# A change to a kernel

A Trainium2 kernel in raw Bass. Each change is traced through the code before it is run; then its result is given, and at the end why.

## The inputs

From the reference program:

~~~python
D_MODEL = 1024
BATCH = 1
SEQ = 256
DEPTH = 2
POOL_GROUPS = 4
POOL_GROUP_DIM = 64
POOL_WINDOWS = (2, 4, 8, 16)
D_POOL = POOL_GROUPS * POOL_GROUP_DIM
D_CONV = 256
CONV_WIDTH = 31
N_HEADS = 8
N_KV_HEADS = 2
HEAD_DIM = 64
D_ATTN = N_HEADS * HEAD_DIM
D_KV = N_KV_HEADS * HEAD_DIM
IDX_HEADS = 8
IDX_DIM = 64
TOPK_MAX = 256
Q_BLOCK = 128
ROPE_THETA = 10000.0
N_BRANCH = 3
IN_SIZES = (D_POOL, 2 * D_CONV, D_ATTN, D_KV, D_KV, IDX_HEADS * IDX_DIM, IDX_DIM, IDX_HEADS, N_BRANCH * D_MODEL)
D_IN = sum(IN_SIZES)
D_FF = 2816
FFN_CONV_WIDTH = 3
LN_EPS = 1e-5
DEEPNORM_ALPHA = (2 * DEPTH) ** 0.25
DEEPNORM_BETA = (8 * DEPTH) ** -0.25
DEPTH_2 = 4
GRID_W = 64
CTX_LEN = 256
N_MIXERS = 3
MIX_WIDTH = D_MODEL
A_HEADS = 16
A_KV_HEADS = 4
A_GROUP = A_HEADS // A_KV_HEADS
A_IN = A_HEADS * HEAD_DIM + 2 * A_KV_HEADS * HEAD_DIM + MIX_WIDTH
B_HEADS = MIX_WIDTH // HEAD_DIM
WIN_H = 8
WIN_W = 16
B_IN = 3 * B_HEADS * HEAD_DIM + MIX_WIDTH
C_V_DIM = 2 * HEAD_DIM
def setup_inputs(seed=0):
    out = dict(first_inputs(seed))
    for name, value in second_inputs(seed + 1).items():
        if name != "x":
            out[name + "_2"] = value
    return out
def setup_inputs(seed=0):
    import zlib
    import numpy as np
    out = dict(_drawn_inputs(seed))
    spreads = {}
    factors = {'b_in': 5.788,
     'conv_dw_b': 7.286,
     'conv_ln_g': 8.0,
     'conv_ln_b': 8.0,
     'ffn_dw_b': 6.487,
     'norm_g_2': 8.0,
     'ada_b_2': 7.906,
     'a_q_g_2': 8.0,
     'a_k_g_2': 8.0,
     'b_q_g_2': 8.0,
     'b_k_g_2': 8.0,
     'b_rpb_2': 8.0,
     'c_q_g_2': 8.0,
     'c_k_g_2': 8.0,
     'c_lam_q1_2': 64.0,
     'c_lam_k1_2': 64.0,
     'c_lam_q2_2': 7.067,
     'c_lam_k2_2': 8.0,
     'c_subln_g_2': 8.0}
    for name, (base, spread) in spreads.items():
        noise = np.random.default_rng([zlib.crc32(name.encode()), seed]).standard_normal(out[name].shape)
        drawn = base * np.exp(spread * noise) if base else spread * noise
        out[name] = __import__('jax').numpy.asarray(drawn.astype(out[name].dtype))
    for name, factor in factors.items():
        out[name] = (out[name] * factor).astype(out[name].dtype)
    return out
~~~

## The kernel

This version passes the check below. Parts that the changes do not touch are left out, as marked.

~~~python
from contextlib import ExitStack
import math
import concourse.bass as bass
import numpy as np
from concourse import mybir
P = 128
D = 1024
KC = D // P
T = 256
C = 256
N2 = T + C
DEPTH = 2
DEPTH2 = 4
HD = 64
# ... lines 15 to 18 left out
FC = D_FF // P
# ... lines 20 to 28 left out
RING = 4
# ... lines 30 to 48 left out
def const_layout():
    at, out = 0, {}
# ... lines 51 to 67 left out
    for L in range(DEPTH2):
# ... lines 69 to 74 left out
def tile_plan():
    plan, at = "", {}
    def put(name, l, kinds):
        nonlocal plan
        at[name, l] = len(plan)
# ... lines 80 to 83 left out
        at[name, l] = len(plan) - 2
# ... lines 85 to 93 left out
    for L, kind in enumerate(KINDS):
        nk = n_kv_chunks(kind)
# ... lines 96 to 105 left out
def build_program(nc, wall, consts, pos, x_in, ctx_in, nbias, y_out):
    F = mybir.dt.float32
    FR = mybir.dt.float32r
# ... lines 109 to 112 left out
    with ExitStack() as stack:
# ... lines 114 to 120 left out
        arena_at = nc.sbuf_base - 4 * 4 * KC * N2
# ... lines 122 to 131 left out
        kT = arena[:, 8192:12288].rearrange("p (k n) -> p k n", k=KC)
# ... lines 133 to 143 left out
        ff_hi = split_buffer("ff_hi", [FC, T], 4096)
        ff_lo = split_buffer("ff_lo", [FC, T], 4096 + FC * T)
        v1 = arena[:, 14336:14608]
        wi = arena[:, 14608:14624]
# ... lines 148 to 154 stand in the diff
        sc_c = sb("sc_c", [P, 2 * KC])
        th_c = sb("th_c", [P, 2 * KC])
        ada = sb("ada", [P, DEPTH2, 24, 2])
# ... lines 158 to 164 stand in the diff
        scratch = sb("scratch", [P, 4 * N2])
        eb = scratch[:, 0:2 * N2].rearrange("p (a n) -> p a n", a=2)
        osb = scratch[:, 2 * N2:4 * N2].rearrange("p (a t n) -> p a t n", a=2, t=4)
        o1 = scratch[:, 2 * N2:4 * N2].rearrange("p (a n) -> p a n", a=2)
        zt = sb("zt", [P, 2, N2]); zh = sb("zh", [P, 2, N2]); zs = sb("zs", [P, 2, N2])
# ... lines 170 to 176 stand in the diff
        upool = r1f[:, 1100:1100 + 2 * (16 + T)].rearrange("p (j t) -> p j t", j=2)
        ypool, yconv, oT1 = d1[:, 0:2, :], d1[:, 2:4, :], d1[:, 4:8, :]
        pmix = zs[:, :, 0:T]
        ptmp = zh[:, :, 0:272]
        score = eb[:, 0, 0:384]; amask = eb[:, 1, 0:384]
        relu = raw[:, :, 0:384]
        e1 = shf[:, :, 0:384]
        yev = pt
        mev = rot
        fst = d1[:, 0:6, :]
# ... lines 187 to 206 left out
        def cc(name, i=0, n=1):
            o, _ = CL[name]
            return cst[:, o + i:o + i + n]
# ... lines 210 to 213 left out
        names = """ss_used pads consts_in pos_in x_in ctx_in bias_in0 bias_in1 bias_in2 bias_in3 out_done
            hi_ready split_done h_hi_ready h_full h_ctx ada_gate gated_split bank_read act_step dve_step pool_step dve_setup pool_setup rope_args rope_tab c_tanh c_ready half_ready
            mean_ready centred squared var_ready var_read sq_summed rstd_ready normed h_ready r_ready x2_ready x2_sq ada_evac ada_row ada_col
            raw_ready shuffled sin_mul roped raw_used vw_evac v1_ready
            conv_ab conv_in conv_done cmean conv_centred csq cvar crstd conv_n conv_t yconv_ready
            pool_in pool_mixed pool_mm ypool_ready
# ... lines 220 to 226 stand in the diff
        def lo_parts(eng, who, last, state):
            while state["lo"] <= min(last, N_TILES - 1):
# ... lines 229 to 234 stand in the diff
                        .then_inc(slot_used[t % RING], 1)
        block = stack.enter_context(nc.Block())
        def units(kind, need_ctx):
            tiles = (0, 1, 2) if need_ctx else (0, 1)
# ... lines 239 to 244 stand in the diff
            return 4 if kind == "C" else 2
        def closes(kind, u):
            return kind != "C" or u[1] == 1
        def kbase(L):
            return sum(n_kv_chunks(KINDS[i]) for i in range(L))
        def vbase(L):
            return kbase(L)
        def rbase(L):
            return 10 * DEPTH + kbase(L) + KC * L
        def turned(R):
            return R - (kbase(2) - kbase(1) + KC if R >= rbase(2) else 0)
# ... lines 256 to 281 left out
        def _(sp):
# ... lines 283 to 287 left out
            sp.dma_start(x2[:, :, T:N2], ctx_in).then_inc(S["ctx_in"], 16)
            whole = N_TILES // RING
            with sp.Fori(1, whole) as g:
                for s in range(RING):
                    sp.wait_ge(slot_used[s], g)
                    sp.dma_start(ring[:, s, :, :], wall[g * RING + s].rearrange("p (k n) -> p k n", k=KC)).then_inc(wslot[s], 16)
            for t in range(whole * RING, N_TILES):
                sp.wait_ge(slot_used[t % RING], t // RING)
                sp.dma_start(ring[:, t % RING, :, :], wall[t].rearrange("p (k n) -> p k n", k=KC)).then_inc(wslot[t % RING], 16)
# ... lines 297 to 301 left out
        def _(pe):
            n = dict(tile=0, g=0, s=0, t=0, o=0, h=0, ada=0)
            c_vec = sc_c[:, :].rearrange("p (k v) -> p k v", v=2)
            def tile(after=0):
                t = n["tile"] + after
                if PLAN[t] == "R":
                    pe.wait_ge(wslot[t % RING], 16 * (t // RING + 1))
                    return ring[:, t % RING, :, :]
                return split_tile(t)
            def split_tile(t):
                pe.wait_ge(slot_used[t % RING], t // RING + 1)
                q = int(SPLIT_NO[t]) % SPLITS
                return w_hi[:, q, :, :], w_lo[:, q, :, :]
            def tile_done(ins):
                t = n["tile"]
                ins.then_inc(slot_used[t % RING] if PLAN[t] == "R" else S["split_done"], 1)
# ... lines 318 to 328 left out
            def chunk(rhs, N, wait=None, at=None):
# ... lines 330 to 368 left out
            def layer_norm(i, first=None):
                h = lambda k: (g_hi[:, k, :], g_lo[:, k, :])
                at = n["tile"]
# ... lines 372 to 406 left out
            def block1(l):
# ... lines 408 to 425 left out
                for i in range(NG):
                    gate = chunk(h, T)
                    u = i - ATT_LAG
                    if i < 8:
# ... lines 430 to 435 left out
                        bk = sbk[s % 2]
# ... lines 437 to 440 left out
                    if 0 <= u < 8:
# ... lines 442 to 446 left out
                        bk = sbk[s % 2]
# ... lines 448 to 537 left out
            def block2(L):
                kind, need_ctx = KINDS[L], L < DEPTH2 - 1
                nk = n_kv_chunks(kind)
                NQ = N2 if need_ctx else T
# ... lines 542 to 549 left out
                def ones_head(j):
                    pe.wait_ge(S["k_sq"], kbase(L) + j + 1)
                    if j:
                        pe.wait_ge(S["ss_used"], kbase(L) + j)
# ... lines 554 to 566 left out
                for j in range(nk):
                    run(chunk(h(N2), N2, h_wait if j == 0 else None))
                    if j:
                        ones_head(j - 1)
                def q_sums(c):
                    pe.wait_ge(S["q_sq"], L * KC + c + 1)
                    if c == 0:
                        pe.wait_ge(S["ss_used"], kbase(L) + nk)
# ... lines 575 to 579 left out
                run(chunk(h(NQ), NQ))
                ones_head(nk - 1)
                run(chunk(h(NQ), NQ))
                q_sums(0)
                us = units(kind, need_ctx)
                NU = len(us)
                def scores(c, u):
                    t, a = us[u][0], HD * us[u][1]
                    kc = c // 4 if kind == "A" else c
# ... lines 589 to 602 stand in the diff
                def to_keys(c, u):
                    U = c * NU + u
                    if kind == "C":
                        pe.wait_ge(S["comb_ready"], (c * NU + u) // 2 + 1)
                    else:
                        pe.wait_ge(S["exp_done"], ebase(L) + U + 1)
                    src = eb[:, (U // 2) % 2, :] if kind == "C" else pr[:, U % 3, :]
                    transpose_bank(lambda j: src[:, j * P:(j + 1) * P], 4)
                    turned_at[c, u] = n["t"]
                def values(c, u):
                    t, hh = us[u]
# ... lines 614 to 616 left out
                    if c == 0 and (u < 2):
                        pe.wait_ge(S["v_ready"], vbase(L) + nk)
# ... lines 619 to 631 left out
                def out_to_features(c):
                    pe.wait_ge(S["osb_ready"], L * KC + c + 1)
# ... lines 634 to 636 left out
                for c in range(KC):
# ... lines 638 to 652 left out
                    for u in range(NU):
# ... lines 654 to 656 left out
                        if past[lags] and closes(kind, us[past[lags][1]]):
                            to_keys(*past[lags])
                        if kind != "C":
                            gemm_part()
                        if past[lags + 1] and closes(kind, us[past[lags + 1][1]]):
# ... lines 662 to 668 stand in the diff
                    ada_columns()
                to_keys(*last[-1])
                values(*last[-2])
                w, out = [tile(), tile(1)], [bank(), bank()]
                def w_out_part(m):
                    for k in range(KC - 1):
                        if m == 0:
                            pe.wait_ge(S["gated_split"], L * KC + k + 1)
                        product(out[m][:, 0:NQ], w[m], k, (h_hi[:, k, 0:NQ], h_lo[:, k, 0:NQ]), k == 0, False)
# ... lines 678 to 695 left out
        def _(act):
            n = dict(tile=0, g=0, step=0, ada=0, row=0, hi=0)
            def seq(ins):
                n["step"] += 1
                ins.then_inc(S["act_step"], 1)
                act.wait_ge(S["act_step"], n["step"])
            def op(tiles=1, at=None):
                n["tile"] += tiles
                if at is not None:
                    act.wait_ge(S["split_done"], int(SPLIT_NO[at]) + 1)
                elif tiles:
                    hi_parts(n["tile"] - 1 + AHEAD)
                    t = n["tile"] - 1
                    if PLAN[t] == "R":
                        act.wait_ge(slot_used[t % RING], t // RING + 1)
# ... lines 711 to 714 left out
            def hi_parts(last):
                while n["hi"] <= min(last, N_TILES - 1):
                    t = n["hi"]
                    n["hi"] += 1
                    if PLAN[t] != "R":
                        q = int(SPLIT_NO[t])
                        act.wait_ge(wslot[t % RING], 16 * (t // RING + 1))
                        if q >= SPLITS:
                            act.wait_ge(S["split_done"], q - SPLITS + 1)
                        act.activation(w_hi[:, q % SPLITS, :, :], ring[:, t % RING, :, :], ACT.Copy).then_inc(S["hi_ready"], 1)
            def ada_row_out():
# ... lines 726 to 732 left out
                act.sem_inc(S["bank_read"], 1)
                act.sem_inc(S["ada_row"], 1)
                n["row"] += 1
            def ada_columns_out():
# ... lines 737 to 741 left out
                act.sem_inc(S["bank_read"], 1)
                act.sem_inc(S["ada_evac"], 1)
# ... lines 744 to 747 left out
            def layer_norm(i, b_name, first=True):
# ... lines 749 to 752 left out
                for m in range(KC):
                    act.wait_ge(S["centred"], i * KC + m + 1)
                    act.activation(sq8[:, m, :], d1[:, m, :], ACT.Square).then_inc(S["squared"], 1)
                act.wait_ge(S["var_ready"], i + 1)
                seq(act.activation(lnv[:, 0:T], ob[:, 0:T], ACT.Ln, bias=EPC[:, 0:1]))
                act.sem_inc(S["var_read"], 1)
                seq(act.activation(rstd[:, 0:T], lnv[:, 0:T], ACT.Exp, scale=-0.5))
                act.activation(zh[:, 0, 0:T], rstd[:, 0:T], ACT.Square).then_inc(S["rstd_ready"], 1)
                for m in range(KC):
                    act.wait_ge(S["normed"], i * KC + m + 1)
                    if first:
                        act.activation(g_hi[:, m, :], nrm(m), ACT.Identity, bias=cc(b_name, m)).then_inc(S["h_hi_ready"], 1)
                    else:
                        act.activation(x2[:, m, 0:T], d1[:, m, :], ACT.Identity, bias=cc(b_name, m)).then_inc(S["h_full"], 1)
                for _ in range(FILL[i]):
                    ada_row_out()
                if first:
                    act.wait_ge(S["h_ready"], (i + 1) * KC)
                    for m in range(KC):
                        act.activation(x2[:, m, 0:T], nrm(m), ACT.Identity, bias=cc(b_name, m)).then_inc(S["h_full"], 1)
                else:
                    ada_columns_all(FILL[i])
            def block1(l):
                layer_norm(2 * l, f"ln2_b{l - 1}" if l else "ln_in_b")
                early = n["tile"] - 2 - 4 * FILL[2 * l]
                def plain(name, j, k):
                    b = op(0, early + k) if k < 2 else op()
                    R = 10 * l + k
# ... lines 781 to 850 left out
                for m in range(KC):
# ... lines 852 to 855 left out
                    act.activation(yev[:, m % 2, :], b[:, :], ACT.Copy, scale=0.5).then_inc(S["bank_read"], 1)
# ... lines 857 to 859 left out
                    act.sem_inc(S["bank_read"], 1)
                    act.sem_inc(S["y_evac"], 1)
# ... lines 862 to 866 left out
                for j in range(FC):
                    J = l * FC + j
                    for v in range(2):
# ... lines 870 to 873 left out
                        act.activation(fst[:, e, :], b[:, 0:T], ACT.Identity, bias=cc(f"ffn_b{l}", v * FC + j),
                                       scale=cc(f"ffn_w{l}", 3 * (v * FC + j) + 2)).then_inc(S["ff_evac"], 1)
# ... lines 876 to 883 left out
            def ff_tanh(J):
# ... lines 885 to 887 left out
                act.activation(sbk[J % 2][:, 0:T], fst[:, 2 * (J % 3), :], ACT.Tanh, scale=0.5).then_inc(S["ff_tanh"], 1)
            def residual_chunk(l, which, m, tiles):
# ... lines 890 to 894 left out
                act.sem_inc(S["bank_read"], 1)
                act.sem_inc(S["mix_evac"], 1)
            def block2(L):
                kind, need_ctx = KINDS[L], L < DEPTH2 - 1
                nk = n_kv_chunks(kind)
                NQ = N2 if need_ctx else T
                us = units(kind, need_ctx)
                NU = len(us)
# ... lines 903 to 923 left out
                for m in range(KC):
                    act.wait_ge(S["h_ctx"], L * KC + m + 1)
                    act.activation(h_hi[:, m, :], h2[:, m, :], ACT.Copy).then_inc(S["h_hi_ready"], 1)
                def evac_qk(R, dst_sq, gain, signal, N):
                    b = op()
                    seq(act.activation(dst_sq, b[:, 0:N], ACT.Square))
                    if R >= 2:
                        act.wait_ge(S["raw_used"], R - 1)
                    act.activation(raw[:, R % 2, 0:N], b[:, 0:N], ACT.Identity, scale=gain).then_inc(S["raw_ready"], 1)
                    act.wait_ge(S["raw_ready"], R + 1)
                    act.sem_inc(S["bank_read"], 1)
                    act.sem_inc(signal, 1)
                def rk(j):
# ... lines 937 to 939 left out
                    if J >= 2:
                        act.wait_ge(S["roped"], rbase(L) + j - 1 if j >= 2 else rbase(L))
                    seq(act.activation(zt[:, j % 2, :], lnv, ACT.Exp, scale=-0.5))
                    act.activation(zh[:, j % 2, :], zt[:, j % 2, :], ACT.Square).then_inc(S["rk_ready"], 1)
                for j in range(nk):
                    b = op()
                    seq(act.activation(vv[:, :, j * P:(j + 1) * P], b[:, :].rearrange("p (t n) -> p t n", t=4), ACT.Copy))
                    act.sem_inc(S["bank_read"], 1)
                    act.sem_inc(S["v_ready"], 1)
                    if j == 0:
                        for _ in range(FILL_RMS[L]):
                            ada_columns_out()
                for j in range(nk):
# ... lines 953 to 960 stand in the diff
                    if Z >= 2:
                        act.wait_ge(S["zs_ready"], Z - 1)
                    act.activation(zt[:, c % 2, 0:NQ], b[:, 0:NQ], ACT.Tanh, scale=0.5)
                    seq(act.activation(zh[:, c % 2, 0:NQ], b[:, 0:NQ], ACT.Copy, scale=GS if kind == "C" else 0.5))
                    act.sem_inc(S["bank_read"], 1)
                    act.sem_inc(S["z_evac"], 1)
                turned_n = tbase(L)
                def keys(c, u):
# ... lines 969 to 971 left out
                    act.activation(pt[:, (c * NU + u) // 2 % 2, :], tb[:, :], ACT.Copy).then_inc(S["t_read"], 1)
                def output_squares(c):
                    act.wait_ge(S["osb_full"], c + 1)
                    for t in range(4):
                        ins = act.activation(sq[:, 1, t * P:(t + 1) * P], osb[:, c % 2, t, :], ACT.Square, scale=2.0 ** -32, accum_out=OSS[:, t:t + 1])
                    ins.then_inc(S["oss_ready"], 1)
                def subln(c):
                    nonlocal turned_n
                    turned_n += 1
                    act.wait_ge(S["ors_ready"], c + 1)
                    for t in range(4):
                        ins = act.activation(osb[:, c % 2, t, :], osb[:, c % 2, t, :], ACT.Copy, scale=ORS[:, t:t + 1])
                    ins.then_inc(S["osb_ready"], 1)
                OT, lags = turn_step(kind), lag(kind)
                past = [None] * 4
# ... lines 987 to 992 stand in the diff
                        if u == 0 and c:
                            evac_z(c)
                        U = ebase(L) + c * NU + u
                        i4 = U % 4
                        t, hh = us[u]
                        s = U - 8 * DEPTH + 16 * DEPTH
                        act.wait_ge(S["s_max"], U + 1)
                        dst = pr[:, (c * NU + u) % 3, :]
                        if kind == "C" and c * NU + u >= 3:
                            act.wait_ge(S["comb_ready"], (c * NU + u - 3) // 2 + 1)
                        if kind == "B" and t < 2:
                            ins = act.activation(dst, eb[:, U % 2, :], ACT.Exp, bias=NBm[:, 2 * i4:2 * i4 + 1], accum_out=SUM[:, 2 * i4:2 * i4 + 1])
                        else:
                            src = sbk[s % 2]
                            for q in range(1 if t < 2 else 2):
                                rq = RQ[:, 8 * (c % 2) + 2 * (t + q) + hh:8 * (c % 2) + 2 * (t + q) + hh + 1]
                                a, z = (0, N2) if t < 2 else (q * C, (q + 1) * C)
                                ins = act.activation(dst[:, a:z], src[:, a:z], ACT.Exp, scale=rq, bias=NBm[:, 2 * i4 + q:2 * i4 + q + 1],
                                                     accum_out=SUM[:, 2 * i4 + q:2 * i4 + q + 1])
                        ins.then_inc(S["exp_done"], 1)
                        if kind == "C":
                            past = [(c, u)] + past[:3]
                            if past[lags] and closes(kind, us[past[lags][1]]):
                                keys(*past[lags])
                            if past[lags + 1] and past[lags + 1][1] == NU - 1:
# ... lines 1018 to 1024 stand in the diff
                for _ in range(FILL_SLOT[L]):
                    ada_columns_out()
                if kind == "C":
                    keys(KC - 1, NU - 1)
# ... lines 1029 to 1031 left out
                for m in range(KC):
# ... lines 1033 to 1039 left out
                    act.sem_inc(S["bank_read"], 1)
                    act.sem_inc(S["yo_evac"], 1)
            act.wait_ge(S["rope_args"], 1)
            act.activation(cos1, d1[:, 0, :], ACT.Sin)
            act.activation(sin1, d1[:, 1, :], ACT.Sin).then_inc(S["rope_tab"], 1)
            act.wait_ge(S["lam_sum"], 1)
            act.activation(LAM[:, 2:4], LAM[:, 0:2], ACT.Exp).then_inc(S["lam_exp"], 1)
            act.activation(th_c[:, :], cw("c"), ACT.Tanh, scale=0.5).then_inc(S["c_tanh"], 1)
# ... lines 1048 to 1053 left out
        def _(dve):
# ... lines 1055 to 1057 left out
            def seq(ins):
                n["step"] += 1
                ins.then_inc(S["dve_step"], 1)
                dve.wait_ge(S["dve_step"], n["step"])
            def refine(y, y2, mean_sq, scale, eps, read=None):
# ... lines 1063 to 1065 left out
                if read:
                    dve.sem_inc(S[read], 1)
                seq(dve.scalar_tensor_tensor(y2, y2, -0.5, x, ALU.mult, ALU.mult))
                seq(dve.scalar_tensor_tensor(y, y2, 1.5, y, ALU.add, ALU.mult))
            def layer_norm(i, g_name, b_name=None):
                dve.wait_ge(S["mean_ready"], i + 1)
                for m in range(KC):
                    dve.tensor_tensor(d1[:, m, :], r1[:, m, :], st[:, 0:T], ALU.subtract).then_inc(S["centred"], 1)
# ... lines 1074 to 1084 left out
                for m in range(KC):
                    dve.scalar_tensor_tensor(nrm(m) if b_name else d1[:, m, :], d1[:, m, :], cc(g_name, m), rs, ALU.mult, ALU.mult).then_inc(S["normed"], 1)
# ... lines 1087 to 1091 left out
            def rope_start(R, N, cos, dst):
                dve.wait_ge(S["raw_ready"], R + 1)
                if turned(R) >= 2:
                    dve.wait_ge(S["sin_mul"], turned(R) - 1)
                dve.stream_shuffle(shf[:, R % 2, 0:N], raw[:, R % 2, 0:N], [(i + 16) % 32 for i in range(32)]).then_inc(S["shuffled"], 1)
                seq(dve.tensor_tensor(dst, raw[:, R % 2, 0:N], cos, ALU.mult))
                dve.sem_inc(S["raw_used"], 1)
            def rope_end(R, N, dst, scale=None):
                dve.wait_ge(S["sin_mul"], turned(R) + 1)
                ins = dve.tensor_tensor(dst, dst, rot[:, R % 2, 0:N], ALU.add)
                if scale is not None:
                    seq(ins)
                    ins = dve.tensor_tensor(dst, dst, scale, ALU.mult)
                ins.then_inc(S["roped"], 1)
# ... lines 1106 to 1108 left out
            def block1(l):
# ... lines 1110 to 1208 left out
                for half_ in range(2):
                    dve.wait_ge(S["t_ready"], n["t"] + 1)
                    seq(dve.tensor_copy(oT1[:, 2 * half_:2 * half_ + 2, :], tb[:, :].rearrange("p (c t) -> p c t", c=2)))
                    dve.sem_inc(S["t_read"], 1)
                    n["t"] += 1
                dve.sem_inc(S["oT_ready"], 1)
# ... lines 1215 to 1228 left out
                for j in range(FC):
                    J = l * FC + j
                    for v in range(2):
# ... lines 1232 to 1238 left out
                        dve.sem_inc(S["bank_read"], 1)
                        if v == 0:
                            dve.sem_inc(S["ff_conv"], 1)
# ... lines 1242 to 1247 left out
            def ff_gate(l, J, j):
# ... lines 1249 to 1255 left out
                dve.tensor_tensor(ff_lo[:, j, :], ff, ff_hi[:, j, :].bitcast(F), ALU.subtract).then_inc(S["ff_ready"], 1)
# ... lines 1257 to 1262 left out
            def block2(L):
                kind, need_ctx = KINDS[L], L < DEPTH2 - 1
                nk = n_kv_chunks(kind)
                NQ = N2 if need_ctx else T
                us = units(kind, need_ctx)
                NU = len(us)
# ... lines 1269 to 1279 left out
                for m in range(KC):
                    dve.wait_ge(S["h_hi_ready"], n["h"] * KC + m + 1)
                    dve.tensor_tensor(h_lo[:, m, :], h2[:, m, :], h_hi[:, m, :].bitcast(F), ALU.subtract).then_inc(S["h_ready"], 1)
                n["h"] += 1
                dve.wait_ge(S["ada_evac"], 6 * (L + 1))
# ... lines 1285 to 1297 stand in the diff
                    R = rbase(L) + j
                    if kind != "B":
                        rope_start(R, N2, cc("cosx", 0, N2), kT[:, j, :])
                    dve.wait_ge(S["rk_ready"], kbase(L) + j + 1)
                    refine(zt[:, j % 2, :], zh[:, j % 2, :], st[:, :], 1.0 / HD, EPS, "ss_used")
                    if kind == "B":
                        plain_qk(R, N2, kT[:, j, :], zt[:, j % 2, :])
# ... lines 1305 to 1318 stand in the diff
                    dve.tensor_scalar(RQP[:, a:a + NQ // HD], st[:, 0:NQ // HD], HD * EPS, None, ALU.add).then_inc(S["qss_read"], 1)
                def biggest(c, u):
                    U = ebase(L) + c * NU + u
                    s = U + 8 * DEPTH
                    i2 = 2 * (U % 4)
                    t, hh = us[u]
                    bk = sbk[s % 2]
# ... lines 1326 to 1329 left out
                    if kind == "B" and t < 2:
# ... lines 1331 to 1336 left out
                        if t == 1:
                            dve.sem_inc(S["nb_used"], 1)
# ... lines 1339 to 1345 left out
                def combine(c, u):
                    U = ebase(L) + c * NU + u
                    t, hh = us[u]
# ... lines 1349 to 1378 left out
                def output(c, u):
                    U = ebase(L) + c * NU + u
                    t, hh = us[u]
# ... lines 1382 to 1386 left out
                    for q in range(w):
                        tile_ = t + q
                        if kind == "C":
                            dst = osb[:, c % 2, tile_, :]
                            ins = dve.tensor_copy(dst, ob[:, q * W:(q + 1) * W])
                        else:
                            dst = osb[:, c % 2, tile_, hh * HD:(hh + 1) * HD]
# ... lines 1394 to 1398 left out
                    if u == NU - 1:
                        dve.sem_inc(S["osb_full" if kind == "C" else "osb_ready"], 1)
                def gate_out(c):
# ... lines 1402 to 1404 left out
                    seq(dve.tensor_tensor(gated[:, place(c), 0:NQ], tb[:, 0:NQ], zs[:, c % 2, 0:NQ], ALU.mult))
                    dve.sem_inc(S["t_read"], 1)
                    dve.sem_inc(S["gated_ready"], 1)
                def place(c):
                    return (c + nk) % KC
                def split_gated(c):
                    x = gated[:, place(c), 0:NQ]
                    seq(dve.tensor_copy(h_hi[:, c, 0:NQ], x))
# ... lines 1413 to 1418 stand in the diff
                n_split = 0
# ... lines 1420 to 1426 stand in the diff
                            combine(*past[1])
                        if past[lags] and closes(kind, us[past[lags][1]]):
                            group(*past[lags])
                        if past[lags + 1] and closes(kind, us[past[lags + 1][1]]):
# ... lines 1431 to 1440 stand in the diff
                                n_split += 1
                last = [(KC - 1, u) for u in range(NU) if closes(kind, us[u])]
                if kind == "C":
                    combine(*last[-1])
# ... lines 1445 to 1449 left out
                for m in range(KC):
                    dve.wait_ge(S["yo_evac"], L * KC + m + 1)
                    dve.tensor_tensor(x2[:, m, 0:NQ], x2[:, m, 0:NQ], rot[:, m % 2, 0:NQ], ALU.add).then_inc(S["x2_ready"], 1)
# ... lines 1453 to 1476 left out
            dve.sem_inc(S["rope_args"], 1)
# ... lines 1478 to 1483 left out
            dve.sem_inc(S["lam_sum"], 1)
            seq(dve.tensor_scalar(GS, cc("subln"), 0.5 * (1 - LAMBDA_INIT), None, ALU.mult))
            dve.wait_ge(S["lam_exp"], 1)
# ... lines 1487 to 1494 left out
            dve.sem_inc(S["dve_setup"], 1)
# ... lines 1496 to 1502 left out
        def _(pool):
            n = dict(step=0, lo=0)
            def seq(ins):
                n["step"] += 1
                ins.then_inc(S["pool_step"], 1)
                pool.wait_ge(S["pool_step"], n["step"])
            def sin_mul(R, N, sin):
                pool.wait_ge(S["shuffled"], turned(R) + 1)
                if R >= 2:
                    pool.wait_ge(S["roped"], R - 1)
                pool.tensor_tensor(rot[:, R % 2, 0:N], shf[:, R % 2, 0:N], sin, ALU.mult).then_inc(S["sin_mul"], 1)
            def split_to(last):
                lo_parts(pool, "P", last, n)
            def window_sums(l):
# ... lines 1517 to 1545 left out
                pool.tensor_tensor(pmix[:, 1, :], pmix[:, 1, :], u[:, 1, 16:E], ALU.subtract).then_inc(S["pool_mixed"], 1)
            def block1(l):
# ... lines 1548 to 1553 left out
                for j in range(5, 10):
                    split_to(AT["heads", l] + 12 + j - 5 + AHEAD)
                    sin_mul(10 * l + j, T, sin1)
                    pool.wait_ge(S["sin_mul"], turned(10 * l + j) + 1)
                    next(sums)
                for i in range(NG):
                    t = AT["gates", l] + i + AHEAD
                    split_to(t)
                    if i <= KC:
                        pool.wait_ge(slot_used[t % RING], t // RING + 1)
                        next(sums, None)
                for m in range(KC):
# ... lines 1566 to 1571 left out
                    pool.tensor_tensor(m_lo[:, m, :], x, m_hi[:, m, :].bitcast(F), ALU.subtract).then_inc(S["merged_ready"], 1)
                split_to(AT["down", l])
            def block2(L):
                kind, need_ctx = KINDS[L], L < DEPTH2 - 1
                nk = n_kv_chunks(kind)
                NQ = N2 if need_ctx else T
                us = units(kind, need_ctx)
                NU = len(us)
                def load_bias(head):
                    if head >= 4:
                        pool.wait_ge(S["nb_used"], head - 3)
# ... lines 1583 to 1587 left out
                for m in range(KC):
                    pool.wait_ge(S["normed"], (5 + L) * KC + m + 1)
                    pool.tensor_scalar(h2[:, m, T:N2], h2[:, m, T:N2], mod[:, m, 1:2], ada[:, L, m, 1:2], ALU.mult, ALU.add).then_inc(S["h_ctx"], 1)
# ... lines 1591 to 1599 left out
                def q_pow(c):
                    a = 8 * (c % 2)
                    w = NQ // HD
                    pool.wait_ge(S["qss_read"], L * KC + c + 1)
                    pool.tensor_tensor(RQ[:, a:a + w], RQP[:, a:a + w], PW[:, 0:w], ALU.pow).then_inc(S["rq_ready"], 1)
                def z_side(c):
                    Z = L * KC + c
                    pool.wait_ge(S["z_evac"], Z + 1)
                    if c >= 2:
# ... lines 1609 to 1615 stand in the diff
                    if kind == "C" and c:
                        subln_pow(c - 1)
                    z_side(c)
                    if kind == "B":
                        for head in (2 * c + 4, 2 * c + 5):
# ... lines 1621 to 1626 stand in the diff
                if kind == "C":
                    subln_pow(KC - 1)
                for m in range(KC):
                    split_to(AT["w_out", L] + m + AHEAD)
            def subln_pow(c):
                pool.wait_ge(S["oss_ready"], c + 1)
# ... lines 1633 to 1636 left out
                pool.tensor_tensor(ORS, ORS, OSM, ALU.mult).then_inc(S["ors_ready"], 1)
# ... lines 1638 to 1650 left out
def pack_weights(a):
# ... lines 1652 to 1657 left out
    two = np.concatenate([ROPE_ORDER, HD + ROPE_ORDER])
# ... lines 1659 to 1692 left out
    seen = {"A": 0, "B": 0, "C": 0}
    for L, kind in enumerate(KINDS):
# ... lines 1695 to 1698 left out
        nk = n_kv_chunks(kind)
# ... lines 1700 to 1751 left out
    two = np.concatenate([ROPE_ORDER, HD + ROPE_ORDER])
# ... lines 1753 to 1775 left out
    seen = {"A": 0, "B": 0, "C": 0}
    for L, kind in enumerate(KINDS):
# ... lines 1778 to 1814 left out
~~~

## The check

Each version is built for the chip and then run in the instruction-level simulator with its race detector on. The run must end, and the outputs must be finite and agree with the reference within bounds. A version can fail by a data race, a semaphore race, a deadlock, NaN or inf, wrong values, a read of memory that it has not written, or a refusal by the build. The simulator fills memory that was never written with NaN and refuses most reads of bytes that still belong to an earlier tile. The race detector takes semaphore waits and drains, with what follows from them, as order. Queue order serves between TensorE's matmuls and transposes, except in the row-tile case below; on another engine it does not order a compute instruction's write after an earlier compute instruction's read, whatever the distance. It also counts as data races, when nothing orders them, two engines on one PSUM bank and 32-partition quadrant, reads included; two matmuls from different row tiles of one tiling mode into one bank and quadrant; and two Pool instructions in which different Q7 cores both read or both write the same 16 partitions, the cores being counted from each operand's start partition. A wait on an engine's compute instruction covers its earlier compute instructions. Most reads of SBUF or PSUM bytes last written under another tensor's name are refused, padding included.

## Change 1, to the kernel above

~~~diff
--- before.py
+++ after.py
@@ -148,7 +148,9 @@
         half = arena[:, 15360:15360 + DEPTH * (4 + NG + 2)].rearrange("p (l n) -> p l n", l=DEPTH)
         cos1 = arena[:, 15872:16128]; sin1 = arena[:, 16128:16384]
         r1 = sb("r1", [P, KC, T])
+        r1_at = nc.sbuf_base - 4 * KC * T
         d1 = sb("d1", [P, KC, T])
+        d1_at = nc.sbuf_base - 4 * KC * T
         sq = sb("sq", [P, 4, N2])
         sq8 = sq[:, :, :].rearrange("p a (b t) -> p (a b) t", b=2)
         rstd = sb("rstd", [P, N2])
@@ -158,7 +160,10 @@
         mod = sb("mod", [P, KC, 2])
         raw = sb("raw", [P, 2, N2])
         shf = sb("shf", [P, 2, N2])
+        shf_at = nc.sbuf_base - 4 * 2 * N2
         rot = sb("rot", [P, 2, N2])
+        rot_at = nc.sbuf_base - 4 * 2 * N2
+        assert r1_at % 32 == d1_at % 32 == shf_at % 32 == rot_at % 32 == 0
         pt = sb("pt", [P, 2, N2])
         pr = sb("pr", [P, 3, N2])
         lnv = pr[:, 0, :]
@@ -170,7 +175,11 @@
         small = sb("small", [P, P])
         r1f = r1[:, :, :].rearrange("p k t -> p (k t)")
         nb_sb = r1f.rearrange("p (h n) -> p h n", h=4)
-        qT = d1[:, 4:8, :].rearrange("p (s a) t -> p s (a t)", s=2)
+        q_both = nc.alloc_sbuf_tensor_at("q_both", [P, 2, 2, N2], FR, offset=d1_at)
+        k_twice = nc.alloc_sbuf_tensor_at("k_twice", [P, 2, 2, N2], FR, offset=r1_at)
+        k_twice_even = nc.alloc_sbuf_tensor_at("k_twice_even", [P, 2, N2], FR, offset=shf_at)
+        k_twice_odd = nc.alloc_sbuf_tensor_at("k_twice_odd", [P, 2, N2], FR, offset=rot_at)
+        k_low = nc.alloc_sbuf_tensor_at("k_low", [P, KC, N2], FR, offset=arena_at + 4 * 8192)
         W1 = TAPS - 1 + T
         cpad = r1f[:, 0:2 * W1].rearrange("p (j t) -> p j t", j=2)
         cacc = r1f[:, 576:576 + 2 * T].rearrange("p (j t) -> p j t", j=2)
@@ -220,7 +229,8 @@
             s_ready s_relu relu_used score_ready s_max exp_done t_ready t_read o_ready o_read oT_ready
             y_evac y_gated merged_ready mix_evac mix_used ff_evac ff_conv ff_tanh ff_ready
             k_sq ss_ready rk_ready q_sq qss_ready qss_read rq_ready z_evac zs_ready gated_ready comb_ready
-            oss_ready ors_ready osb_ready osb_full nb_used v_ready k_used lam_sum lam_exp gs_ready yo_evac yo_used st_read""".split()
+            oss_ready ors_ready osb_ready osb_full nb_used v_ready k_used lam_sum lam_exp gs_ready yo_evac yo_used st_read
+            q_hi_ready q_split k_hi_ready k_split""".split()
         S = {n: sem(n) for n in names}
         wslot = [sem(f"wslot{i}") for i in range(RING)]
         slot_used = [sem(f"slot_used{i}") for i in range(RING)]
@@ -229,6 +239,7 @@
                 t = state["lo"]
                 state["lo"] += 1
                 if PLAN[t] == who:
+                    state["split"] = t
                     q = int(SPLIT_NO[t])
                     eng.wait_ge(S["hi_ready"], q + 1)
                     eng.tensor_tensor(w_lo[:, q % SPLITS, :, :], ring[:, t % RING, :, :], w_hi[:, q % SPLITS, :, :].bitcast(F), ALU.subtract)\
@@ -239,6 +250,12 @@
             if kind == "C":
                 return [(t, m) for t in tiles for m in range(2)]
             return [(t, hh) for hh in range(2) for t in tiles]
+        def k_high(kind, kc, hh):
+            if kind == "B":
+                return (k_twice_odd if kc % 2 else k_twice_even)[:, hh, :]
+            return k_twice[:, kc % 2, hh, :]
+        def q_evac_at(NU):
+            return NU // 2 - 1
         def lag(kind):
             return 2 if kind == "C" else 1
         def turn_step(kind):
@@ -589,14 +606,14 @@
                     s = n["s"]
                     wait_scores_read(pe, s - 2)
                     if u == 0:
-                        pe.wait_ge(S["roped"], rbase(L) + nk + c + 1)
+                        pe.wait_ge(S["q_split"], L * KC + c + 1)
+                        pe.wait_ge(S["k_split"], kbase(L) + (nk if kind == "A" else c + 1))
                     bk = sbk[s % 2]
-                    q = qT[a:a + HD, c % 2, :]
-                    if t < 2:
-                        ins = pe.matmul(bk[:, :], q[:, t * P:(t + 1) * P], kT[a:a + HD, kc, :], start=True, stop=True)
-                    else:
-                        pe.matmul(bk[:, 0:C], q[:, 2 * P:3 * P], kT[a:a + HD, kc, T:N2], start=True, stop=True)
-                        ins = pe.matmul(bk[:, C:2 * C], q[:, 3 * P:4 * P], kT[a:a + HD, kc, T:N2], start=True, stop=True)
+                    q = q_both[:, c % 2, us[u][1], :]
+                    kh, kl = k_high(kind, kc, us[u][1]), k_low[a:a + HD, kc, :]
+                    for tile_, to, at, w in ((t, 0, 0, N2),) if t < 2 else ((2, 0, T, C), (3, C, T, C)):
+                        pe.matmul(bk[:, to:to + w], q[:, tile_ * P:(tile_ + 1) * P], kh[:, at:at + w], start=True, stop=False)
+                        ins = pe.matmul(bk[:, to:to + w], q[a:a + HD, tile_ * P:(tile_ + 1) * P], kl[:, at:at + w], start=False, stop=True)
                     ins.then_inc(S["s_ready"], 1)
                     n["s"] += 1
                 turned_at = {}
@@ -662,7 +679,7 @@
                             values(*past[lags + 1])
                         if u == OT and c:
                             out_to_features(c - 1)
-                        if u == NU - 2 and c + 1 < KC:
+                        if u == q_evac_at(NU) + 1 and c + 1 < KC:
                             q_sums(c + 1)
                 last = [(KC - 1, u) for u in range(NU) if closes(kind, us[u])]
                 for _ in range(FILL_SLOT[L]):
@@ -953,8 +970,24 @@
                     evac_qk(rbase(L) + j, sq[:, j % 2, :], cc(f"kg{L}"), S["k_sq"], N2)
                     if j:
                         rk(j - 1)
+                def k_split_high(j):
+                    for hh in range(2):
+                        a = HD * hh
+                        for to in (0, HD):
+                            ins = act.activation(k_high(kind, j, hh)[to:to + HD, :], kT[a:a + HD, j, :], ACT.Copy)
+                    ins.then_inc(S["k_hi_ready"], 1)
+                def q_split_high(c):
+                    R = rbase(L) + nk + c
+                    if kind != "B":
+                        act.wait_ge(S["roped"], R + 1)
+                    for hh in range(2):
+                        a = HD * hh
+                        ins = act.activation(q_both[a:a + HD, c % 2, hh, 0:NQ], raw[a:a + HD, R % 2, 0:NQ], ACT.Copy)
+                    ins.then_inc(S["q_hi_ready"], 1)
                 def evac_q(c):
                     evac_qk(rbase(L) + nk + c, sq[:, 2 + c % 2, 0:NQ], cc(f"qg{L}"), S["q_sq"], NQ)
+                    if kind == "B":
+                        q_split_high(c)
                 def evac_z(c):
                     b = op()
                     Z = L * KC + c
@@ -987,6 +1020,10 @@
                 evac_q(0)
                 rk(nk - 1)
                 act.wait_ge(S["roped"], rbase(L) + nk)
+                for j in range(2 if kind == "A" else 1):
+                    k_split_high(j)
+                if kind != "B":
+                    q_split_high(0)
                 evac_z(0)
                 for c in range(KC):
                     for u in range(NU):
@@ -1018,7 +1055,11 @@
                                 output_squares(past[lags + 1][0])
                             if u == OT - 1 and c:
                                 subln(c - 1)
-                        if u == NU // 2 and c + 1 < KC:
+                        if u == 1 and kind != "A" and c + 1 < KC:
+                            k_split_high(c + 1)
+                        if u == min(q_evac_at(NU) + 2, NU - 1) and kind != "B" and c + 1 < KC:
+                            q_split_high(c + 1)
+                        if u == q_evac_at(NU) and c + 1 < KC:
                             evac_q(c + 1)
                         if c == KC - 1 and FILL_SLOT[L] and u in ((NU // 2, NU - 1) if FILL_SLOT[L] == 2 else (NU - 1,)):
                             ada_row_out()
@@ -1285,13 +1326,9 @@
                 for v in range(2):
                     dve.tensor_tensor(ada[:, L, 2 * KC:3 * KC, v], ada[:, L, 2 * KC:3 * KC, v], bias[:, 2 * KC:3 * KC], ALU.add)\
                         .then_inc(S["ada_gate"], 1)
-                def plain_qk(R, N, dst, scale=None):
+                def plain_qk(R, N, dst, scale):
                     dve.wait_ge(S["raw_ready"], R + 1)
-                    if scale is None:
-                        ins = dve.tensor_copy(dst, raw[:, R % 2, 0:N])
-                    else:
-                        ins = dve.tensor_tensor(dst, raw[:, R % 2, 0:N], scale, ALU.mult)
-                    seq(ins)
+                    seq(dve.tensor_tensor(dst, raw[:, R % 2, 0:N], scale, ALU.mult))
                     dve.sem_inc(S["roped"], 1)
                     dve.sem_inc(S["raw_used"], 1)
                 for j in range(nk):
@@ -1305,14 +1342,32 @@
                     else:
                         rope_end(R, N2, kT[:, j, :], zt[:, j % 2, :])
                 def q_start(c):
+                    R = rbase(L) + nk + c
                     if kind != "B":
-                        rope_start(rbase(L) + nk + c, NQ, cc("cosx", 0, NQ), qT[:, c % 2, 0:NQ])
+                        x = raw[:, R % 2, 0:NQ]
+                        dve.wait_ge(S["raw_ready"], R + 1)
+                        dve.wait_ge(S["sin_mul"], turned(R) - 1)
+                        dve.stream_shuffle(shf[:, R % 2, 0:NQ], x, [(i + 16) % 32 for i in range(32)]).then_inc(S["shuffled"], 1)
+                        seq(dve.tensor_tensor(x, x, cc("cosx", 0, NQ), ALU.mult))
                 def q_end(c):
-                    R, dst = rbase(L) + nk + c, qT[:, c % 2, 0:NQ]
+                    R = rbase(L) + nk + c
+                    if kind != "B":
+                        rope_end(R, NQ, raw[:, R % 2, 0:NQ])
+                def q_split_low(c):
+                    R = rbase(L) + nk + c
+                    dve.wait_ge(S["q_hi_ready"], L * KC + c + 1)
+                    for hh in range(2):
+                        a, to = HD * hh, HD * (1 - hh)
+                        ins = dve.tensor_tensor(q_both[to:to + HD, c % 2, hh, 0:NQ], raw[a:a + HD, R % 2, 0:NQ],
+                                                q_both[a:a + HD, c % 2, hh, 0:NQ].bitcast(F), ALU.subtract)
+                        if hh == 0:
+                            n["step"] += 1
+                            ins.then_inc(S["dve_step"], 1)
+                    seq(ins)
+                    dve.sem_inc(S["q_split"], 1)
+                    dve.sem_inc(S["raw_used"], 1)
                     if kind == "B":
-                        plain_qk(R, NQ, dst)
-                    else:
-                        rope_end(R, NQ, dst)
+                        dve.sem_inc(S["roped"], 1)
                 def q_rms(c):
                     a = 8 * (c % 2)
                     dve.wait_ge(S["qss_ready"], L * KC + c + 1)
@@ -1413,6 +1468,7 @@
                     dve.tensor_tensor(h_lo[:, c, 0:NQ], x, h_hi[:, c, 0:NQ].bitcast(F), ALU.subtract).then_inc(S["gated_split"], 1)
                 q_start(0)
                 q_end(0)
+                q_split_low(0)
                 q_rms(0)
                 OT, lags = turn_step(kind), lag(kind)
                 past = [None] * 4
@@ -1420,7 +1476,7 @@
                 for c in range(KC):
                     for u in range(NU):
                         biggest(c, u)
-                        if u == NU - 1 and c + 1 < KC:
+                        if u == min(q_evac_at(NU) + 2, NU - 1) and c + 1 < KC:
                             q_end(c + 1)
                         past = [(c, u)] + past[:3]
                         if kind == "C" and past[1] and closes(kind, us[past[1][1]]):
@@ -1431,10 +1487,12 @@
                             output(*past[lags + 1])
                         if u == OT and c:
                             gate_out(c - 1)
-                        if u == NU - 2 and c + 1 < KC:
+                        if u == q_evac_at(NU) + 1 and c + 1 < KC:
                             q_start(c + 1)
+                        if u == min(q_evac_at(NU) + 2, NU - 1) and c + 1 < KC:
+                            q_rms(c + 1)
                         if u == NU - 1 and c + 1 < KC:
-                            q_rms(c + 1)
+                            q_split_low(c + 1)
                         if c == KC - 1:
                             while n_split < min(2 * u + 2, KC - 1 if u >= OT else KC - 2):
                                 split_gated(n_split)
@@ -1609,7 +1667,16 @@
                         pool.wait_ge(S["gated_ready"], Z - 1)
                     seq(pool.tensor_tensor(zs[:, c % 2, 0:NQ], zt[:, c % 2, 0:NQ], zh[:, c % 2, 0:NQ], ALU.mult))
                     pool.tensor_tensor(zs[:, c % 2, 0:NQ], zs[:, c % 2, 0:NQ], zh[:, c % 2, 0:NQ], ALU.add).then_inc(S["zs_ready"], 1)
+                def k_split_low(j):
+                    pool.wait_ge(slot_used[n["split"] % RING], n["split"] // RING + 1)
+                    pool.wait_ge(S["k_hi_ready"], kbase(L) + j + 1)
+                    for hh in range(2):
+                        a = HD * hh
+                        seq(pool.tensor_tensor(k_low[a:a + HD, j, :], kT[a:a + HD, j, :], k_high(kind, j, hh)[a:a + HD, :].bitcast(F), ALU.subtract))
+                    pool.sem_inc(S["k_split"], 1)
                 q_side(0)
+                for j in range(2 if kind == "A" else 1):
+                    k_split_low(j)
                 q_pow(0)
                 for c in range(KC):
                     split_to(AT["qz", L] + 2 * c + 1 + AHEAD)
@@ -1621,6 +1688,8 @@
                             if head < 16:
                                 load_bias(head)
                     if c + 1 < KC:
+                        if kind != "A":
+                            k_split_low(c + 1)
                         q_side(c + 1)
                         q_pow(c + 1)
                 split_to(AT["w_out", L] + 1)
~~~

### Trace

1. The diff, hunk by hunk.
 - Allocation: `r1_at`, `d1_at`, `shf_at`, `rot_at`; new FR tensors `q_both` over `d1`, `k_twice` over `r1`, `k_twice_even` over `shf`, `k_twice_odd` over `rot`, `k_low` over arena elements 8192 on. `qT` goes.
 - Semaphores: `q_hi_ready`, `q_split`, `k_hi_ready`, `k_split`.
 - `lo_parts` records `state["split"]`; helpers `k_high`, `q_evac_at`.
 - PE `scores`: two matmuls per region, new waits. `q_sums` moves to `q_evac_at(NU) + 1`.
 - ACT: `k_split_high`, `q_split_high`; `evac_q` moves one unit earlier.
 - DVE: `plain_qk` loses a case; `q_start` and `q_end` rope in place in `raw`; `q_split_low` is new; the places of these calls move.
 - Pool: `k_split_low`.

2. Sizes. `r1` and `d1` are 8*256 = 2048 elements per partition, 8192 bytes. `q_both` and `k_twice` are 2*2*512 = 2048 elements, an exact fit. `shf` and `rot` are 2*512 = 1024 elements, as are their aliases. `k_low` is 8*512 = 4096 elements, exactly `kT = arena[:, 8192:12288]`. No new space is taken.

3. Score arithmetic. ACT writes q high at `[a:a+HD]` of `q_both[:, c%2, hh]`; DVE writes q low at `[to:to+HD]`, with to = 64 for hh 0 and 0 for hh 1. `k_split_high` copies k high into both halves. The 128-row matmul gives (q_hi + q_lo)·k_hi, and the 64-row one adds q_hi·k_lo. Are all read bytes written? For NQ = 256 the units have t < 2, so columns 0:256 suffice. Values are right.

4. Does the accumulation keep its bits? For t = 2 each half runs `start=True` and then `start=False`, and the second half starts only after the first has ended, on disjoint columns. The second `first_mm` clears bits, not data, as the Trainium skill's PSUM page says. Closed. Both 64-row matmuls of one bank in a unit share `a`, so they do not come from different row tiles of one tiling mode. A bank's next use is held by `wait_scores_read(pe, s - 2)`.

5. Operand legality. `q_split_low` reads `raw[a:]` and `q_both[a:]`, both starting at the same quadrant; the output starts elsewhere, which the two-input rule does not restrict. `k_split_low` has every operand at `a`, in SBUF, so Pool may run it. Its output overlaps its input `kT` exactly, element for element. ACT's copy between partition halves starts at 0 or 64.

6. `k_low` and names. Does anything read `kT` after `k_low` overwrote it? Printed readers of the finished chunk j are `k_split_high(j)` and `k_split_low(j)`, and the second waits `k_hi_ready >= kbase(L) + j + 1`. For hh 1, partitions 64 to 127 still hold arena data. Later writes of that region go through the arena name before being read. The definition of `gated` is left out.

7. Reuse of k buffers, kind C, c = 3. ACT at u = 1 writes `k_twice[:, 0]` for chunk 4, last read for chunk 2. The exp at (3, 1) waited `s_max`, which follows PE's scores of (3, 1), hence all of chunk 2. Pool's read for chunk 2 precedes `k_split`, for which PE waited. Closed. Whether B's first bias loads into `r1` come after layer 0's reads of `k_twice` depends on lines left out.

8. Counts, layer 0. K ropes bring `roped` to rbase + nk. `q_end(0)` brings rbase + nk + 1, which `q_split_high(0)` waits as R + 1. `q_split_low(0)` waits `q_hi_ready` 1 and raises `q_split` to 1, which PE awaits. `raw_used`: `evac_q(1)` needs R - 1 = rbase + nk, met by the k chunks. `evac_q(2)` needs one more, given by `q_split_low(0)`. For B, `roped` is raised once per q in `q_split_low`. No cycle appears here.

9. Placement for NU = 6: ACT evacuates at u = 2, PE sums and DVE `q_start` at u = 3, `q_end` and `q_split_high` at u = 4, `q_split_low` at u = 5. For NU = 4: 1, 2, 3, 3. DVE's low split comes after its own `q_end`, so ACT's wait on `roped` can be met. The pacing of `gemm_part` is in left-out lines.

10. The in-place rope on DVE. The old `rope_start` shuffled from `raw` into `shf` and then multiplied `raw` into a different buffer `dst`. The new `q_start` has

 `dve.stream_shuffle(shf[:, R % 2, 0:NQ], x, ...).then_inc(S["shuffled"], 1)`
 `seq(dve.tensor_tensor(x, x, cc("cosx", 0, NQ), ALU.mult))`

 with `x = raw[:, R % 2, 0:NQ]`. The shuffle reads x; the multiply writes the same x. What stands between them? `seq` is called on the multiply after it is issued: it adds an increment and a wait on `dve_step` after the multiply. The shuffle's increment goes to `shuffled`, and DVE has no wait on `shuffled`. The waits on `raw_ready` and `sin_mul` stand before the shuffle; `sin_mul >= turned(R) - 1` concerns the shuffle two turns back.

11. Could queue order close this? The check states that on an engine other than TensorE it does not order a write after an earlier read, whatever the distance. The Trainium skill's VectorE page describes a DRAIN between operations, but calls it a start-to-start gap and not a fence; that page's measurements concern read-after-write. The drain that the check counts is an explicit one, and none is printed here. So the shuffle's read of `raw` and the multiply's write are unordered, in `q_start(0)` of the first block2 layer whose kind is not B, and again for each of its eight chunks.

12. Neighbouring same-engine pairs. In `rope_end` the add into `raw` follows the multiply, which `seq` waited. In `q_split_low` the two instructions touch different hh slices and only read `raw`; `seq(ins)` then covers both before `q_split` and `raw_used`. ACT's `q_split_high` reads `raw` after `roped`, and the next writer waits `raw_used`. In `k_split_high` the four copies write disjoint quarters. These are ordered.

13. Weighing. The unordered pair in `q_start` is met on every schedule, since no semaphore wait lies between read and write. Steps 2 to 9 show no earlier build refusal, unwritten read or deadlock in the printed lines; the `r1` bias load and gemm pacing remain unseen and would come later. The forecast is a data race on `raw` between `stream_shuffle` and the in-place cosine multiply.

Verdict before the run: it fails with a data race (chance of passing: 8 in 100).

### Result

The version passed the check. It also gave the right result on a Trainium2 chip.

## Why change 1 passed

A near version failed with a data race:

~~~text
RaceCondition: Serialization hazard (Pool instruction with Q7 core 4 reading SBUF partitions 64-79 then Pool instruction with Q7 core 0 reading SBUF partitions 64-79): the earlier instruction is Pool instruction #269 and engine Pool is only synchronized with Pool instructions through #267 when the current instruction issues; two Q7 cores both reading, or both writing, the same 16 SBUF partitions at the same time can corrupt data and hang the Pool engine (seen on trn2 hardware). Make the Pool engine wait for the earlier instruction's completion before it issues the current one.
Earlier instruction:
[cut]
~~~

From that version to this one:

~~~diff
--- before.py
+++ after.py
@@ -240,4 +240,5 @@
                 state["lo"] += 1
                 if PLAN[t] == who:
+                    state["split"] = t
                     q = int(SPLIT_NO[t])
                     eng.wait_ge(S["hi_ready"], q + 1)
@@ -1668,12 +1669,9 @@
                     pool.tensor_tensor(zs[:, c % 2, 0:NQ], zs[:, c % 2, 0:NQ], zh[:, c % 2, 0:NQ], ALU.add).then_inc(S["zs_ready"], 1)
                 def k_split_low(j):
+                    pool.wait_ge(slot_used[n["split"] % RING], n["split"] // RING + 1)
                     pool.wait_ge(S["k_hi_ready"], kbase(L) + j + 1)
                     for hh in range(2):
                         a = HD * hh
-                        ins = pool.tensor_tensor(k_low[a:a + HD, j, :], kT[a:a + HD, j, :], k_high(kind, j, hh)[a:a + HD, :].bitcast(F), ALU.subtract)
-                        if hh == 0:
-                            n["step"] += 1
-                            ins.then_inc(S["pool_step"], 1)
-                    seq(ins)
+                        seq(pool.tensor_tensor(k_low[a:a + HD, j, :], kT[a:a + HD, j, :], k_high(kind, j, hh)[a:a + HD, :].bitcast(F), ALU.subtract))
                     pool.sem_inc(S["k_split"], 1)
                 q_side(0)
~~~

The easiest place to break is Pool's `k_split_low`. Counted from the operand's start partition, the hh 0 instruction (start 0, 64 rows) puts cores 0 to 3 on partitions 0 to 63. The hh 1 instruction (start 64) puts core 0 on 64 to 79. A preceding 128-row instruction puts core 4 there.

The message names that pair: core 4 reading 64-79, then core 0 reading 64-79. hh 0 does not reach 64-79, so #269 is not hh 0. It is likely the weight split in `lo_parts`, which increments `slot_used` with no Pool wait, and the current one is hh 1. In the near version hh 0 increments `pool_step` but nothing waits before hh 1.

This version waits on `slot_used[n["split"] % RING]` and puts each half in `seq(...)`. The `seq` on hh 0 holds hh 1 until hh 0 is complete, and by the check's rule that covers earlier Pool instructions. It also covers `z_side`'s last add, which only increments `zs_ready` and which the `slot_used` wait does not reach in the loop. The `seq` on hh 1 protects the next full-height instruction. The two-core rule comes from the check and the message.

The DVE shuffle and in-place multiply also passed; no printed wait explains that.

The trace in hindsight. Step 13's forecast went wrong; step 10 only reads the code, and reads it correctly. Step 13 took `dve.stream_shuffle(shf[:, R % 2, 0:NQ], x, ...)` and then `seq(dve.tensor_tensor(x, x, cc("cosx", 0, NQ), ALU.mult))` as a certain race report on `raw`. It is true that no printed wait stands between them, and the check's sentence on a write after an earlier read points to a report. The run gave none, so the forecast of a report is refuted, though the printed text does not say why. Step 11 reports the skill page correctly: the DRAIN is a start-to-start gap and not a fence, and the measured failures are read-after-write only. That page therefore did not establish a failure for this write after a read.

Step 5 stopped at "Pool may run it". It did not map cores for `kT[a:a + HD, j, :]` at a = 64 against the 128-row split or `z_side`. Step 12 listed neighbours on DVE and ACT and left Pool out. The code's `seq(pool.tensor_tensor(k_low[a:a + HD, j, :], ...))` would have shown both the risk and its closure.

To carry over. When a change adds a Pool instruction whose operands start at a partition other than 0, map its cores from that start against every Pool instruction not yet waited for, before and after it, including ones whose increments only other engines await.
